# A change to a kernel

A Trainium2 kernel in raw Bass for eight cores. Each change is traced through the code before it is run; then its result is given, and at the end why.

## The inputs

From the reference program:

~~~python
D_MODEL = 1024
BATCH = 1
SEQ = 1024
DEPTH = 1
N_META = 16
BLOCK_Q = 128
HEAD_DIM = 64
N_HEADS_DIFF = 8
DIFF_V_DIM = 2 * HEAD_DIM
D_QK_DIFF = 2 * N_HEADS_DIFF * HEAD_DIM
D_DIFF = N_HEADS_DIFF * DIFF_V_DIM
N_HEADS_SB = 16
D_SB = N_HEADS_SB * HEAD_DIM
D_FF = 4 * D_MODEL
ROPE_THETA = 10000.0
EPS = 1e-6
IN_SIZES = [D_QK_DIFF, D_QK_DIFF, D_DIFF, D_SB, D_SB, D_SB, D_MODEL, D_MODEL]
D_IN = sum(IN_SIZES)
kernel_name = "hybrid_diffattn_stickbreaking_gated"
_drawn_inputs = setup_inputs
def setup_inputs(seed: int = 0) -> dict:
    key = jax.random.key(seed)
    ks = jax.random.split(key, 16)
    nrm = jax.random.normal
    f32 = jnp.float32
    return {
        "x": nrm(ks[0], (BATCH, SEQ, D_MODEL), f32),
        "meta_tokens": nrm(ks[1], (N_META, D_MODEL), f32),
        "norm_mix_g": 1.0 + 0.02 * nrm(ks[2], (DEPTH, D_MODEL), f32),
        "w_in": nrm(ks[3], (DEPTH, D_MODEL, D_IN), f32) * D_MODEL ** -0.5,
        "lambda_q1": 0.1 * nrm(ks[4], (DEPTH, HEAD_DIM), f32),
        "lambda_k1": 0.1 * nrm(ks[5], (DEPTH, HEAD_DIM), f32),
        "lambda_q2": 0.1 * nrm(ks[6], (DEPTH, HEAD_DIM), f32),
        "lambda_k2": 0.1 * nrm(ks[7], (DEPTH, HEAD_DIM), f32),
        "subln_g": 1.0 + 0.02 * nrm(ks[8], (DEPTH, DIFF_V_DIM), f32),
        "w_out_a": nrm(ks[9], (DEPTH, D_DIFF, D_MODEL), f32) * D_DIFF ** -0.5,
        "w_out_b": nrm(ks[10], (DEPTH, D_SB, D_MODEL), f32) * D_SB ** -0.5,
        "w_out": nrm(ks[11], (DEPTH, D_MODEL, D_MODEL), f32) * D_MODEL ** -0.5,
        "norm_mlp_g": 1.0 + 0.02 * nrm(ks[12], (DEPTH, D_MODEL), f32),
        "w_up": nrm(ks[13], (DEPTH, D_MODEL, D_FF), f32) * D_MODEL ** -0.5,
        "w_down": nrm(ks[14], (DEPTH, D_FF, D_MODEL), f32) * D_FF ** -0.5,
        "norm_final_g": 1.0 + 0.02 * nrm(ks[15], (D_MODEL,), f32),
    }
def setup_inputs(seed=0):
    import zlib
    import numpy as np
    out = dict(_drawn_inputs(seed))
    spreads = {}
    factors = {'norm_mix_g': 3.14,
     'lambda_k1': 4.285,
     'lambda_q2': 4.548,
     'subln_g': 18.262,
     'norm_mlp_g': 10.147,
     'norm_final_g': 22.929}
    for name, (base, spread) in spreads.items():
        noise = np.random.default_rng([zlib.crc32(name.encode()), seed]).standard_normal(out[name].shape)
        drawn = base * np.exp(spread * noise) if base else spread * noise
        out[name] = __import__('jax').numpy.asarray(drawn.astype(out[name].dtype))
    for name, factor in factors.items():
        out[name] = (out[name] * factor).astype(out[name].dtype)
    return out
~~~

## The kernel

This version passes the check below. Parts that the changes do not touch are left out, as marked.

~~~python
from contextlib import ExitStack
import itertools
import math
import numpy as np
import concourse.bass as bass
from concourse import mybir
F32 = mybir.dt.float32
F32R = mybir.dt.float32r
ALU = mybir.AluOpType
ACT = mybir.ActivationFunctionType
AXX = mybir.AxisListType.X
CORES = 8
P = 128
BANK = 512
D = 1024
KT = D // P
META = 16
LOW_AT = 32
SEQ = 1024
L = META + SEQ
ROWS = SEQ // CORES
HD = 64
UNITS = 8
D_FF = 4 * D
EPS = 1e-6
LAM_INIT = 0.8 - 0.6 * math.exp(-0.3 * 0)
SCALE = 1.0 / math.sqrt(HD)
NEG = -1.0e30
ROPE_THETA = 10000.0
K_CHUNKS = [(0, 352), (352, 344), (696, 344)]
KEY_TILES = SEQ // P + 1
TILE_GROUP = 3
GROUPS = KEY_TILES // TILE_GROUP
SLOT = KT * P
UNIT_SLOTS = 6
S_Q, S_KA, S_KB, S_V = 0, 2, 3, 4
GATE_PRODUCTS = 2 * D // BANK
GATE_SLOTS = 4
FIRST_GATE = UNITS * UNIT_SLOTS
N_SLOTS = FIRST_GATE + GATE_PRODUCTS * GATE_SLOTS
RAW, RING = 3, 4
GATE_RAW = RAW + 2
EARLY = 4
LOADS_BEHIND = {1: (0, 1), 3: (2,), 5: (3,)}
SPLITS_BEHIND = {0: (0, 1), 2: (2,), 3: (3,)}
FIRST_ORDER = (4, 5, 2, 3, 0, 1)
FIRST_PLACES = {4: 2, 5: 3}
SLOT_BEHIND = {4: 2, 5: 3, 6: 4, 7: 5, 8: 0, 9: 1}
FIRST_SLOTS = {i: n for n, i in enumerate(FIRST_ORDER)}
P_Q, P_KA, P_KB, P_V, PRODUCTS = 0, 1, 4, 7, 16
WIDE = 4 * BANK
RAW2, RING2 = 8, 4
HEADS = ("A0", "A1", "B0", "B1")
SCORE_BUF = {"A0": 0, "A1": 1, "B0": 2, "B1": 1}
REST_BUF = {"B0": 3, "B1": 4}
TURN_BUF = {"A": 0, "B0": 2, "B1": 1}
GATE_ITEMS = {
# ... lines 58 to 61 left out
LAST_VALUES = 13
PE_FIRST = {
# ... lines 64 to 67 left out
PE_SECOND = {
# ... lines 69 to 88 left out
PE_LATER = {
# ... lines 90 to 102 left out
    (15, 1): [("turn", "u", "A", 2), ("values", "u", "A", 1)],
}
def pe_table(u):
    return {0: PE_FIRST, 1: PE_SECOND}.get(u, PE_LATER)
def pe_items():
    for u in range(UNITS):
        for p in itertools.product(range(PRODUCTS), range(2)):
            for kind, whose, what, g in pe_table(u).get(p, []):
                yield u, p, kind, u if whose == "u" else u - 1, what, g
    for n, items in GATE_ITEMS.items():
        for kind, what, g in items:
            yield UNITS, (n, 1), kind, UNITS - 1, what, g
ITEMS = list(pe_items())
TURN_NO = {(w, x, g): n for n, (_, _, k, w, x, g) in enumerate([i for i in ITEMS if i[2] == "turn"])}
PROB_NO = {k: n for n, k in enumerate([k for k in TURN_NO if k[1] != "q"])}
VALUE_NO = {(w, x, g): n for n, (_, _, k, w, x, g) in enumerate([i for i in ITEMS if i[2] == "values"])}
FIRST_PRODUCTS = [P_V, P_V + 1, P_V + 2, P_KA, P_KB, P_V + 3, P_KA + 1, P_KB + 1, P_V + 4, P_KA + 2, P_KB + 2, P_V + 5, P_Q, *range(P_V + 6, PRODUCTS)]
TOKENS_FOR = {P_KA: 3, P_KB: 3, P_KA + 1: 6, P_KB + 1: 6, P_KA + 2: 8, P_KB + 2: 8, P_Q: KEY_TILES} | {P_V + t: t for t in range(KEY_TILES)}
TURN_BEHIND = {P_V: 2, P_V + 1: 3, P_V + 2: 4, P_KA: 5, P_KB: 6, P_V + 3: 7, P_KB + 1: 8, P_V + 4: 9}
ORDER = [(0, p) for p in FIRST_PRODUCTS] + [(u, p) for u in range(1, UNITS) for p in range(PRODUCTS)]
ORDER += [(UNITS, g) for g in range(GATE_PRODUCTS)]
PRODUCT_NO = {k: n for n, k in enumerate(ORDER)}
def key_col(t):
    return 0 if t == 0 else META + P * (t - 1)
def words(ap):
    return ap.bitcast(F32)
class Scratch:
    def __init__(self, nc):
        self.nc, self.ctx, self.used = nc, ExitStack(), []
    def __enter__(self):
        return self
    def __exit__(self, *a):
        if self.used and a[0] is None:
            self.nc.clear_and_free_semaphores(self.used)
            self.nc.all_engine_barrier()
        return self.ctx.__exit__(*a)
    def free_memory(self):
        self.ctx.close()
    def sb(self, name, shape, dt=F32):
        return self.ctx.enter_context(self.nc.sbuf_tensor(name, shape, dt))
    def sem(self, name):
        self.used.append(self.nc.alloc_semaphore(name))
        return self.used[-1]
    def sems(self, name, n):
        return [self.sem(f"{name}{i}") for i in range(n)]
class RowSlots:
    def __init__(self, s, first_low, first_raw, table_high, first_high, gates, raws, ob):
        def stacks(x):
            return [x[:, 2 * b:2 * b + 2, :].rearrange("p h c -> p (h c)")[:, 0:WIDE] for b in range(2)]
        self.gates = [gates[:, g, :] for g in range(2)]
        self.high = [table_high[:, :, :].rearrange("p t c -> p (t c)")[:, 0:WIDE], first_high[:, :]]
        self.low = stacks(first_low)
        self.first_raw, self.raw = stacks(first_raw), [raws[:, i, :] for i in range(RAW2 - 2)]
        self.ob = [ob[:, i, 0:D] for i in (0, 3)]
        self.first_loaded, self.raw_loaded = s.sems("f_first_loaded", 2), s.sems("f_raw_loaded", RAW2)
        self.hi_done, self.lo_done = s.sem("f_w_hi_done"), s.sem("f_w_lo_done")
        self.ob_hi_done, self.ob_lo_done = s.sem("f_ob_hi_done"), s.sem("f_ob_lo_done")
        self.x_loaded = s.sem("f_x_loaded")
    def place(self, n):
        return self.first_raw[n] if n < 2 else self.raw[(n - 2) % RAW2]
    def sem(self, n):
        return self.first_loaded[n] if n < 2 else self.raw_loaded[(n - 2) % RAW2]
    def loaded(self, n):
        return self.sem(n), 16 if n < 2 else 16 * ((n - 2) // RAW2 + 1)
def stage_attend(nc, block, s, ps, a, hn_hi, hn_lo, outs, o_ssum, o_gain, tables_at, k_all, att, x_rows, minus_half, ident, rows):
    cos, sin = tables_at[:, 0, :], tables_at[:, 1, :]
    hq_hi, hq_lo = s.sb("hq_hi", [P, KT, ROWS], F32R), s.sb("hq_lo", [P, KT, ROWS], F32R)
    w_raw = s.sb("w_raw", [P, RAW, SLOT])
    w_hi, w_lo = s.sb("w_hi", [P, RING, SLOT], F32R), s.sb("w_lo", [P, RING, SLOT], F32R)
    k_stack = [[k_all[:, 2 * b + h, :] for h in range(2)] for b in range(2)]
    rope = s.sb("rope", [P, 4, K_CHUNKS[0][1]])
    mask = s.sb("mask", [P, L + 1])
    v = s.sb("v", [P, KEY_TILES, 4, 2, HD], F32R)
    at = s.sb("at", [P, 2, 2, TILE_GROUP * P], F32R)
    q_twice = s.sb("q_twice", [P, 4, 2, HD])
    cos_q, sin_q = s.sb("cos_q", [P, HD]), s.sb("sin_q", [P, HD])
    qt_hi, qt_lo = s.sb("qt_hi", [P, 4 * P], F32R), s.sb("qt_lo", [P, 4 * P], F32R)
    o_part = s.sb("o_part", [P, 2, P])
    q_raw, q_sin = (o_part[:, i, :].rearrange("p (h c) -> p h c", h=2) for i in range(2))
    ones = s.sb("ones", [P, 1])
    mx, neg_max, z_sum = s.sb("mx", [P, 2]), s.sb("neg_max", [P, 2]), s.sb("z_sum", [P, 2])
    z_inv, z_coef = s.sb("z_inv", [P, 2]), s.sb("z_coef", [P, 1])
    n_ssum, n_rstd = s.sb("n_ssum", [P, KEY_TILES + 1]), s.sb("n_rstd", [P, KEY_TILES + 1])
    lam_in = s.sb("lam_in", [P, 4, HD])
    lam_s, neg_lam = s.sb("lam_s", [P, 8]), s.sb("neg_lam", [P, 1])
    x_loaded, g_loaded, squared = s.sems("x_loaded", KEY_TILES + 1), s.sem("g_loaded"), s.sem("squared")
    mean_eps, rooted = s.sem("mean_eps"), s.sem("rooted")
    scaled, n_turned = s.sem("scaled"), s.sem("n_turned")
    n_hi_done, n_lo_done = s.sem("n_hi_done"), s.sem("n_lo_done")
    ident_zeroed, ident_made, zeroed = s.sem("ident_zeroed"), s.sem("ident_made"), s.sem("zeroed")
    tables, q_tables, lam_loaded = s.sem("tables"), s.sem("q_tables"), s.sem("lam_loaded")
    lam_step, lam_exp = s.sem("lam_step"), s.sem("lam_exp")
    w_loaded = s.sems("w_loaded", GATE_RAW)
    w_hi_done, w_lo_done, w_used = s.sem("w_hi_done"), s.sem("w_lo_done"), s.sem("w_used")
    q_done, ka_done, kb_done, v_done = s.sem("q_done"), s.sem("ka_done"), s.sem("kb_done"), s.sem("v_done")
    q_copied, ka_copied = s.sem("q_copied"), s.sem("ka_copied")
    q_step, q_roped = s.sem("q_step"), s.sem("q_roped")
    swapped = s.sems("swapped", 2)
    sin_done, cos_done, ka_added = s.sem("sin_done"), s.sem("cos_done"), s.sem("ka_added")
    ka_hi_done, ka_lo_done = s.sem("ka_hi_done"), s.sem("ka_lo_done")
    kb_hi_done, kb_lo_done = s.sem("kb_hi_done"), s.sem("kb_lo_done")
    v_hi_done, v_lo_done = s.sem("v_hi_done"), s.sem("v_lo_done")
    meta_stacked, meta_shifted, meta_summed = s.sem("meta_stacked"), s.sem("meta_shifted"), s.sem("meta_summed")
    scored, masked, maxed, shifted = s.sem("scored"), s.sem("masked"), s.sem("maxed"), s.sem("shifted")
    exped, z_inverted, z_coefed, mixed = s.sem("exped"), s.sem("z_inverted"), s.sem("z_coefed"), s.sem("mixed")
    split_b, scanned, taken = s.sem("split_b"), s.sem("scanned"), s.sem("taken")
    turned, t_hi_done, t_lo_done = s.sem("turned"), s.sem("t_hi_done"), s.sem("t_lo_done")
    valued, o_parted, o_summed, o_squared = s.sem("valued"), s.sem("o_parted"), s.sem("o_summed"), s.sem("o_squared")
    b_folded, b_shifted, b_summed = s.sem("b_folded"), s.sem("b_shifted"), s.sem("b_summed")
    gate_done, gate_copied = s.sem("gate_done"), s.sem("gate_copied")
    S_BANKS, T_BANK, O_BANK = (4, 5, 6), 3, 7
    N_BANKS = ((6, 7), (4, 5))
# ... lines 215 to 221 left out
    def norm_place(t):
        return (0, ROWS) if t == "q" else (0, META) if t == "meta" else (META + t * P, P)
    def normed(n, low, half):
        t = norm_tiles[n]
        c0, m = norm_place(t)
        return ((hq_hi, hq_lo) if t == "q" else (hn_hi, hn_lo))[low][:, half * 4:half * 4 + 4, c0:c0 + m]
    def product_no(u, p):
        return PRODUCT_NO[u, p]
    def slot_no(u, i):
        return UNIT_SLOTS * u + (i if u else FIRST_SLOTS[i])
    def raw(n):
        at, before = (n % RAW, 0) if n < FIRST_GATE else ((n - FIRST_GATE) % GATE_RAW, FIRST_GATE)
        count = (n - before) // (GATE_RAW if before else RAW) + 1 + (before // RAW if at < RAW else 0)
        place = w_raw[:, at, :] if at < RAW else (rope[:, :, :].rearrange("p a c -> p (a c)"), mask)[at - RAW][:, 0:SLOT]
        return place, w_loaded[at], 16 * count
    def place(n):
        return FIRST_PLACES.get(n, n % RING)
    def slot_used(n):
        if n >= FIRST_GATE:
            g, i = divmod(n - FIRST_GATE, GATE_SLOTS)
            return (gate_done, g + 1) if i == GATE_SLOTS - 1 else (w_used, 2 * UNITS + (GATE_SLOTS - 1) * g + i + 1)
        u, i = divmod(n, UNIT_SLOTS)
        if u == 0:
            i = FIRST_ORDER[i]
        return {S_Q: (w_used, 2 * u + 1), S_Q + 1: (q_done, u + 1), S_KA: (ka_done, 3 * u + 3), S_KB: (kb_done, 3 * u + 3),
                S_V: (w_used, 2 * u + 2), S_V + 1: (v_done, KEY_TILES * (u + 1))}[i]
    def head_a(x):
        return ps[:, O_BANK, 0:2 * P].rearrange("p (h x c) -> p h x c", h=2, x=2)[:, :, x, :]
    def fold_place(h):
        return junk[:, (2 * h) * P:(2 * h + 1) * P], junk[0:HD, (2 * h + 1) * P:(2 * h + 2) * P]
    def value_sums(u, t):
        return meta_sum if u and t == 0 else ps[0:META if t == 0 else P, product_no(u, P_V + t) % 3, 0:2 * P]
    def hi(slot, k, n):
        return w_hi[:, place(slot), k * n:(k + 1) * n]
    def lo(slot, k, n):
        return w_lo[:, place(slot), k * n:(k + 1) * n]
    def rotate_queries(engine, u):
        s2 = sin_q[:, :].rearrange("p (x c) -> p x c", x=2)
# ... lines 260 to 269 left out
    def _(sp):
        def load_x(n):
            t = norm_tiles[n]
            src = a["x_rows"] if t == "q" else a["meta_tokens"] if t == "meta" else a["x"][t * P:(t + 1) * P, :]
            sp.dma_start(x_bufs[n][0:norm_place(t)[1], :], src).then_inc(x_loaded[n], 16)
        def load_w(n):
# ... lines 276 to 281 left out
            elif n >= RAW:
                sp.wait_ge(w_lo_done, n + 1 - (GATE_RAW if n >= FIRST_GATE + RAW else RAW))
            sp.dma_start(raw(n)[0], a["w_units"][FIRST_ORDER[n] if n < UNIT_SLOTS else n]).then_inc(raw(n)[1], 16)
        load_x(1)
# ... lines 286 to 304 left out
        def swap(u, c):
            j, n = 3 * u + c, K_CHUNKS[c][1]
            sp.wait_ge(ka_copied, j + 1)
            for q in range(4):
                o, i = 32 * q, 32 * (q ^ 1)
                sp.dma_start(rope[o:o + 32, 2 + j % 2, 0:n], rope[i:i + 32, j % 2, 0:n]).then_inc(swapped[j % 2], 16)
# ... lines 311 to 329 left out
        def load_row_slot(n):
            sp.dma_start(rows.place(n), a["w_rows"][n]).then_inc(rows.sem(n), 16)
        for n in range(FIRST_GATE + 3, N_SLOTS):
            load_w(n)
# ... lines 334 to 343 left out
    def _(pe):
# ... lines 345 to 370 left out
        def queries(u, half):
            out = ps[:, product_no(u, P_Q) % 3, 0:2 * P]
            slot = slot_no(u, S_Q) + half
            pe.wait_ge(w_lo_done, slot + 1)
            for k in range(4 * half, 4 * half + 4):
                x_hi, x_lo = hq_hi[:, k, :], hq_lo[:, k, :]
# ... lines 377 to 380 left out
        def gate_slot(n):
# ... lines 382 to 384 left out
            out, slot = ps[:, product_no(UNITS, g) % 3, :], FIRST_GATE + n
            pe.wait_ge(w_lo_done, slot + 1)
            for j in range(2):
                k = 2 * i + j
# ... lines 389 to 393 left out
        def keys(u, b, c, half):
# ... lines 395 to 397 left out
            if c == 0:
                pe.wait_ge(w_lo_done, slot + 1)
            for k in range(4 * half, 4 * half + 4):
                x_hi, x_lo = hn_hi[:, k, k0:k0 + n], hn_lo[:, k, k0:k0 + n]
# ... lines 402 to 406 left out
        def values(u, t, half):
# ... lines 408 to 410 left out
            if t == 0:
                pe.wait_ge(w_lo_done, slot + 1)
            if u == 1 and t == 0 and half == 0:
                pe.wait_ge(meta_stacked, 2)
# ... lines 415 to 523 left out
    def _(act):
        def square(n):
            m = norm_place(norm_tiles[n])[1]
            act.wait_ge(x_loaded[n], 16)
            if n:
                act.wait_ge(squared, n)
            act.activation(junk[0:m, :], x_bufs[n][0:m, :], ACT.Square, accum_out=n_ssum[0:m, n:n + 1]).then_inc(squared, 1)
        def tokens_high(n):
            m = norm_place(norm_tiles[n])[1]
            for half in range(2):
                act.wait_ge(n_turned, 2 * n + half + 1)
                act.activation(normed(n, 0, half),
                               ps[:, N_BANKS[n % 2][half], :].rearrange("p (k c) -> p k c", c=P)[:, :, 0:m],
                               ACT.Copy).then_inc(n_hi_done, 1)
        def split(n):
            if n >= N_SLOTS:
                return
            act.wait_ge(*raw(n)[1:])
            if n >= RING:
                act.wait_ge(*slot_used(SLOT_BEHIND.get(n, n - RING)))
            act.activation(w_hi[:, place(n), :], raw(n)[0], ACT.Copy).then_inc(w_hi_done, 1)
        def copy_queries(u):
            act.wait_ge(q_done, u + 1)
# ... lines 547 to 553 left out
        def open_gates(g):
            act.wait_ge(gate_done, g + 1)
            act.wait_ge(ka_added, 3 * UNITS)
            dst = rows.gates[g // 2][:, (g % 2) * BANK:(g % 2 + 1) * BANK]
            act.activation(dst, ps[:, product_no(UNITS, g) % 3, :], ACT.Sigmoid).then_inc(gate_copied, 1)
        def copy_keys(u, c):
            j, n = 3 * u + c, K_CHUNKS[c][1]
            act.wait_ge(ka_done, j + 1)
            if j >= 2:
                act.wait_ge(ka_lo_done, j - 1)
            act.activation(rope[:, j % 2, 0:n], ps[:, product_no(u, P_KA + c) % 3, 0:n], ACT.Copy).then_inc(ka_copied, 1)
        def keys_a_high(u, c):
            j, (k0, n) = 3 * u + c, K_CHUNKS[c]
            act.wait_ge(ka_added, j + 1)
            if u:
                act.wait_ge(scored, 3 * (len(HEADS) * (u - 1) + 2))
            act.activation(k_stack[0][0][0:HD, k0:k0 + n], rope[0:HD, j % 2, 0:n], ACT.Copy)
            act.activation(k_stack[0][1][HD:P, k0:k0 + n], rope[HD:P, j % 2, 0:n], ACT.Copy).then_inc(ka_hi_done, 1)
        def keys_b_high(u, c):
            j, (k0, n) = 3 * u + c, K_CHUNKS[c]
            act.wait_ge(kb_done, j + 1)
            if u:
                act.wait_ge(scored, 3 * len(HEADS) * u)
            bank = ps[:, product_no(u, P_KB + c) % 3, 0:n]
            act.activation(k_stack[1][0][0:HD, k0:k0 + n], bank[0:HD, :], ACT.Copy)
            act.activation(k_stack[1][1][HD:P, k0:k0 + n], bank[HD:P, :], ACT.Copy).then_inc(kb_hi_done, 1)
        def meta_shift(u):
            act.wait_ge(v_done, KEY_TILES * u + 1)
            if u > 1:
                act.wait_ge(meta_summed, u - 1)
            act.activation(meta_low, ps[LOW_AT:LOW_AT + META, product_no(u, P_V) % 3, 0:2 * P], ACT.Copy).then_inc(meta_shifted, 1)
# ... lines 585 to 606 left out
        def exp(u, h):
            act.wait_ge(shifted, 2 * u + h + 1)
            act.activation(att[:, h, :], att[:, h, :], ACT.Exp, bias=neg_max[:, h:h + 1],
                           accum_out=z_sum[:, h:h + 1]).then_inc(exped, 1)
        def sigmoids(u, head):
            z, rest = SCORE_BUF[head], REST_BUF[head]
            act.wait_ge(masked, 3 * (len(HEADS) * u + HEADS.index(head) + 1))
            if head == "B1" and u:
                act.wait_ge(taken, 2 * u)
            act.activation(att[:, rest, :], att[:, z, :], ACT.Sigmoid, scale=-1.0).then_inc(split_b, 1)
            act.wait_ge(split_b, 4 * u + (1 if head == "B0" else 3))
            act.activation(att[:, z, :], att[:, z, :], ACT.Sigmoid).then_inc(split_b, 1)
        def shift_b(u, h):
            whole, low = fold_place(h)
            act.wait_ge(b_folded, 2 * u + h + 1)
            if u:
                act.wait_ge(b_summed, 2 * (u - 1) + h + 1)
            act.activation(low, whole[HD:P, :], ACT.Copy).then_inc(b_shifted, 1)
        def out_part(u):
            act.wait_ge(b_folded, 2 * u + 2)
            act.wait_ge(q_roped, min(u + 2, UNITS))
            if u:
                act.wait_ge(o_summed, u)
            act.activation(o_part[:, 0, :].rearrange("p (h c) -> p h c", c=HD), head_a(1), ACT.Copy, scale=z_inv[:, 0:1]).then_inc(o_parted, 1)
# ... lines 631 to 643 left out
        def rows_high(n):
            act.wait_ge(*rows.loaded(n))
            if n == 0:
                act.wait_ge(ka_added, 3 * UNITS)
            else:
                act.wait_ge(v_done, KEY_TILES * UNITS)
            act.activation(rows.high[n], rows.place(n), ACT.Copy).then_inc(rows.hi_done, 1)
        def ob_high(g):
            act.wait_ge(b_summed, 8 * (g + 1))
            if g == 0:
                act.wait_ge(turned, TURN_NO[UNITS - 1, "A", GROUPS - 1] + 1)
            act.activation(rows.ob[0][:, g * BANK:(g + 1) * BANK], outs[:, 1, g * BANK:(g + 1) * BANK], ACT.Copy).then_inc(rows.ob_hi_done, 1)
        def out_square(u):
            act.wait_ge(o_summed, u + 1)
            act.activation(o_part[:, 0, :], outs[:, 0, u * P:(u + 1) * P], ACT.Square, accum_out=o_ssum[:, u:u + 1]).then_inc(o_squared, 1)
# ... lines 659 to 802 left out
    def _(dve):
        def scale(n):
            m = norm_place(norm_tiles[n])[1]
            dve.wait_ge(rooted, n + 1)
            dve.scalar_tensor_tensor(out=x_bufs[n][0:m, :], in0=x_bufs[n][0:m, :], scalar=n_rstd[0:m, n:n + 1],
                                     in1=gain[0:m, :], op0=ALU.mult, op1=ALU.mult).then_inc(scaled, 1)
        def tokens_low(n):
            m = norm_place(norm_tiles[n])[1]
            for half in range(2):
                dve.wait_ge(n_hi_done, 2 * n + half + 1)
                dve.tensor_tensor(normed(n, 1, half),
                                  ps[:, N_BANKS[n % 2][half], :].rearrange("p (k c) -> p k c", c=P)[:, :, 0:m],
                                  normed(n, 0, half), ALU.subtract).then_inc(n_lo_done, 1)
        def split(n):
            if n >= N_SLOTS:
                return
            dve.wait_ge(w_hi_done, n + 1)
            dve.tensor_tensor(w_lo[:, place(n), :], raw(n)[0], w_hi[:, place(n), :], ALU.subtract).then_inc(w_lo_done, 1)
        def times_cos(u, c):
            j, (k0, n) = 3 * u + c, K_CHUNKS[c]
            dve.wait_ge(swapped[j % 2], 64 * (j // 2 + 1))
            dve.tensor_tensor(rope[:, j % 2, 0:n], rope[:, j % 2, 0:n], cos[:, k0:k0 + n], ALU.mult).then_inc(cos_done, 1)
        def add_sin(u, c):
            j, n = 3 * u + c, K_CHUNKS[c][1]
            dve.wait_ge(sin_done, j + 1)
            dve.wait_ge(cos_done, j + 1)
            dve.tensor_tensor(rope[:, j % 2, 0:n], rope[:, j % 2, 0:n], rope[:, 2 + j % 2, 0:n], ALU.add).then_inc(ka_added, 1)
        def stack_low(b, src, k0, n):
            for h in range(2):
                own, other = slice(h * HD, (h + 1) * HD), slice((1 - h) * HD, (2 - h) * HD)
                stack = k_stack[b][h]
                last = dve.tensor_tensor(stack[other, k0:k0 + n], src[own, :], stack[own, k0:k0 + n], ALU.subtract)
            return last
        def keys_a_low(u, c):
            j, (k0, n) = 3 * u + c, K_CHUNKS[c]
            dve.wait_ge(ka_hi_done, j + 1)
            stack_low(0, rope[:, j % 2, 0:n], k0, n).then_inc(ka_lo_done, 1)
        def keys_b_low(u, c):
            j, (k0, n) = 3 * u + c, K_CHUNKS[c]
            dve.wait_ge(kb_hi_done, j + 1)
            stack_low(1, ps[:, product_no(u, P_KB + c) % 3, 0:n], k0, n).then_inc(kb_lo_done, 1)
        def meta_add(u):
            dve.wait_ge(meta_shifted, u)
            if u > 1:
                dve.wait_ge(v_hi_done, KEY_TILES * (u - 1) + 1)
                dve.wait_ge(v_lo_done, KEY_TILES * (u - 1) + 1)
            dve.tensor_tensor(meta_sum, ps[0:META, product_no(u, P_V) % 3, 0:2 * P], meta_low, ALU.add).then_inc(meta_summed, 1)
        def values_low(u, t):
            m = META if t == 0 else P
            dve.wait_ge(v_hi_done, KEY_TILES * u + t + 1)
            dve.tensor_tensor(v[0:m, t, :, 1, :], value_sums(u, t).rearrange("p (b c) -> p b c", c=HD),
                              v[0:m, t, :, 0, :], ALU.subtract).then_inc(v_lo_done, 1)
        def turned_low(u, what, g):
            dve.wait_ge(t_hi_done, TURN_NO[u, what, g] + 1)
            if what == "q":
                dve.tensor_tensor(qt_lo[:, :], ps[:, T_BANK, :], qt_hi[:, :], ALU.subtract).then_inc(t_lo_done, 1)
                return
            ring = PROB_NO[u, what, g] % 2
            dve.tensor_tensor(at[:, ring, 1, :], ps[:, T_BANK, 0:TILE_GROUP * P], at[:, ring, 0, :], ALU.subtract).then_inc(t_lo_done, 1)
        def add_mask(u, head):
            no, strict = len(HEADS) * u + HEADS.index(head), int(head[0] == "B")
            buf = SCORE_BUF[head]
            if u and head == "A1":
                dve.wait_ge(turned, TURN_NO[u - 1, "B1", GROUPS - 1] + 1)
            if u and head == "A0":
                dve.wait_ge(taken, 2 * u)
            if u and head == "B0":
                dve.wait_ge(turned, TURN_NO[u - 1, "B0", GROUPS - 1] + 1)
            if head == "B1":
                dve.wait_ge(mixed, u + 1)
            for c, (k0, n) in enumerate(K_CHUNKS):
                dve.wait_ge(scored, 3 * no + c + 1)
                dve.scalar_tensor_tensor(out=att[:, buf, k0:k0 + n], in0=ps[:, S_BANKS[c], 0:n], scalar=SCALE,
                                         in1=mask[:, strict + k0:strict + k0 + n], op0=ALU.mult, op1=ALU.add).then_inc(masked, 1)
        def row_max(u, h):
            dve.wait_ge(masked, 3 * (len(HEADS) * u + h + 1))
            dve.reduce_max(mx[:, h:h + 1], att[:, h, :], AXX).then_inc(maxed, 1)
            dve.wait_ge(maxed, 2 * u + h + 1)
            dve.tensor_scalar(neg_max[:, h:h + 1], mx[:, h:h + 1], -1.0, None, ALU.mult).then_inc(shifted, 1)
        def mix(u):
            dve.wait_ge(exped, 2 * u + 2)
            dve.reciprocal(z_inv[:, :], z_sum[:, :]).then_inc(z_inverted, 1)
            dve.wait_ge(z_inverted, u + 1)
            dve.tensor_scalar(z_coef[:, :], z_inv[:, 1:2], z_sum[:, 0:1], neg_lam[:, 0:1], ALU.mult, ALU.mult).then_inc(z_coefed, 1)
            dve.wait_ge(z_coefed, u + 1)
            dve.scalar_tensor_tensor(out=att[:, 0, :], in0=att[:, 1, :], scalar=z_coef[:, 0:1], in1=att[:, 0, :],
                                     op0=ALU.mult, op1=ALU.add).then_inc(mixed, 1)
        def scan(u, head):
            no = 2 * u + (0 if head == "B0" else 1)
            dve.wait_ge(split_b, 2 * no + 2)
            r = att[:, REST_BUF[head], :][:, ::-1]
            dve.tensor_tensor_scan(r, r, ones[:, 0:1].broadcast_to([P, L]), 1.0, ALU.mult, ALU.mult).then_inc(scanned, 1)
        def out_sum(u):
            dve.wait_ge(o_parted, u + 1)
            dve.scalar_tensor_tensor(out=outs[:, 0, u * P:(u + 1) * P].rearrange("p (h c) -> p h c", c=HD), in0=head_a(0), scalar=z_inv[:, 0:1],
                                     in1=o_part[:, 0, :].rearrange("p (h c) -> p h c", c=HD), op0=ALU.mult, op1=ALU.add).then_inc(o_summed, 1)
        def fold_b(u, h):
            whole, _ = fold_place(h)
            dve.wait_ge(valued, VALUE_NO[u, f"B{h}", GROUPS - 1] + 1)
            if u:
                dve.wait_ge(b_shifted, 2 * (u - 1) + h + 1)
                dve.wait_ge(b_summed, 2 * (u - 1) + h + 1)
            dve.tensor_reduce(whole, ps[:, O_BANK, 2 * P:4 * P].rearrange("p (x c) -> p c x", x=2), AXX, ALU.add).then_inc(b_folded, 1)
        def rows_low(n):
            dve.wait_ge(rows.hi_done, n + 1)
            dve.tensor_tensor(rows.low[n], rows.place(n), rows.high[n], ALU.subtract).then_inc(rows.lo_done, 1)
        def ob_low(g):
            dve.wait_ge(rows.ob_hi_done, g + 1)
            if g == 0:
                dve.wait_ge(taken, 2 * UNITS - 1)
            dve.tensor_tensor(rows.ob[1][:, g * BANK:(g + 1) * BANK], outs[:, 1, g * BANK:(g + 1) * BANK], rows.ob[0][:, g * BANK:(g + 1) * BANK],
                              ALU.subtract).then_inc(rows.ob_lo_done, 1)
        def sum_b(u, h):
            whole, low = fold_place(h)
            dve.wait_ge(b_shifted, 2 * u + h + 1)
            dve.tensor_tensor(outs[h * HD:(h + 1) * HD, 1, u * P:(u + 1) * P], whole[0:HD, :], low, ALU.add).then_inc(b_summed, 1)
        def values_phase(u):
            add_mask(u, "A1")
            row_max(u, 1)
            values_low(u, 2)
            values_low(u, 3)
            add_mask(u, "B0")
            values_low(u, 4)
            mix(u)
            values_low(u, 5)
            add_mask(u, "B1")
            scan(u, "B0")
            values_low(u, 6)
            turned_low(u, "A", 0)
            values_low(u, 7)
            if u == UNITS - 1:
                rows_low(0)
            turned_low(u, "A", 1)
            values_low(u, 8)
        dve.memset(ones[:, :], 1.0).then_inc(zeroed, 1)
        dve.memset(words(v[:, 0, :, :, :].rearrange("p h x c -> p (h x c)")), 0.0).then_inc(zeroed, 1)
        dve.memset(minus_half[:, :], -0.5).then_inc(zeroed, 1)
        dve.memset(words(meta_stack[:, :, :].rearrange("p k c -> p (k c)")), 0.0).then_inc(zeroed, 1)
        dve.wait_ge(g_loaded, 16)
        for n in range(len(norm_tiles)):
            scale(n)
            if n:
                tokens_low(n - 1)
                for slot in SPLITS_BEHIND.get(n - 1, ()):
                    split(slot)
            if 3 <= n <= 5:
                values_low(0, n - 3)
            elif n == 7:
                keys_b_low(0, 0)
                values_low(0, 3)
            elif n == 8:
                dve.wait_ge(tables, 4 * 16)
                dve.tensor_scalar(o_gain[:, :], o_gain[:, :], 1.0 - LAM_INIT, None, ALU.mult)
                dve.wait_ge(zeroed, 4)
                times_cos(0, 0)
                add_sin(0, 0)
            elif n == 9:
                keys_b_low(0, 1)
                keys_a_low(0, 0)
        tokens_low(9)
        values_low(0, 4)
        times_cos(0, 1)
        add_sin(0, 1)
        split(4)
        keys_a_low(0, 1)
        times_cos(0, 2)
        keys_b_low(0, 2)
        add_sin(0, 2)
        split(5)
        keys_a_low(0, 2)
        values_low(0, 5)
        dve.wait_ge(lam_loaded, 64)
        for n in range(2):
            dve.tensor_tensor(lam_in[:, 2 * n, :], lam_in[:, 2 * n, :], lam_in[:, 2 * n + 1, :], ALU.mult).then_inc(lam_step, 1)
            dve.wait_ge(lam_step, 2 * n + 1)
            dve.reduce_sum(lam_s[:, n:n + 1], lam_in[:, 2 * n, :], AXX).then_inc(lam_step, 1)
        dve.wait_ge(lam_exp, 1)
        dve.tensor_scalar(lam_s[:, 4:5], lam_s[:, 2:3], LAM_INIT, None, ALU.add).then_inc(lam_step, 1)
        dve.wait_ge(lam_step, 5)
        dve.tensor_tensor(neg_lam[:, :], lam_s[:, 3:4], lam_s[:, 4:5], ALU.subtract).then_inc(lam_step, 1)
        dve.wait_ge(lam_step, 6)
        dve.wait_ge(q_tables, 2 * 16)
        rotate_queries(dve, 0)
        split(slot_no(1, S_Q))
        values_low(0, 6)
        turned_low(0, "q", 0)
        split(slot_no(1, S_Q + 1))
# ... lines 990 to 1047 left out
            split(first + S_V)
            turned_low(w, "B0", 1)
            times_cos(u, 0)
            turned_low(u, "q", 0)
            add_sin(u, 0)
            split(first + S_V + 1)
            keys_a_low(u, 0)
            turned_low(w, "B0", 2)
            times_cos(u, 1)
            add_sin(u, 1)
            split(first + UNIT_SLOTS)
            turned_low(w, "B1", 0)
            fold_b(w, 0)
            keys_a_low(u, 1)
            keys_b_low(u, 0)
            times_cos(u, 2)
            add_sin(u, 2)
            sum_b(w, 0)
            turned_low(w, "B1", 1)
            keys_b_low(u, 1)
            keys_a_low(u, 2)
            keys_b_low(u, 2)
            turned_low(w, "B1", 2)
            split(first + UNIT_SLOTS + 1)
            add_mask(u, "A0")
            meta_add(u)
            row_max(u, 0)
            fold_b(w, 1)
            values_low(u, 0)
            values_low(u, 1)
            out_sum(w)
            sum_b(w, 1)
            values_phase(u)
        w, first = UNITS - 1, FIRST_GATE
        turned_low(w, "A", 2)
        split(first + 2)
        split(first + 3)
        for n in range(N_SLOTS - FIRST_GATE):
            if n == 7:
                fold_b(w, 0)
            for kind, what, group in GATE_ITEMS.get(n, []):
                if kind == "turn":
                    turned_low(w, what, group)
            if n == 0:
                scan(w, "B1")
            split(first + n + RING)
            if n == 6:
                ob_low(0)
            if n == 8:
                sum_b(w, 0)
            if n == LAST_VALUES:
                fold_b(w, 1)
                out_sum(w)
            if n == LAST_VALUES + 1:
                sum_b(w, 1)
                rows_low(1)
                ob_low(1)
    @block.gpsimd
    def _(pool):
        def rstd(n):
            m = norm_place(norm_tiles[n])[1]
            pool.wait_ge(squared, n + 1)
            pool.tensor_scalar(n_ssum[0:m, n:n + 1], n_ssum[0:m, n:n + 1], 1.0 / D, EPS, ALU.mult, ALU.add).then_inc(mean_eps, 1)
            pool.wait_ge(mean_eps, n + 1)
            pool.tensor_tensor(n_rstd[0:m, n:n + 1], n_ssum[0:m, n:n + 1], minus_half[0:m, 0:1], ALU.pow).then_inc(rooted, 1)
        def times_sin(u, c):
            j, (k0, n) = 3 * u + c, K_CHUNKS[c]
            pool.wait_ge(swapped[j % 2], 64 * (j // 2 + 1))
            pool.tensor_tensor(rope[:, 2 + j % 2, 0:n], rope[:, 2 + j % 2, 0:n], sin[:, k0:k0 + n], ALU.mult).then_inc(sin_done, 1)
        def take(u, head):
            z, rest = SCORE_BUF[head], REST_BUF[head]
            pool.wait_ge(scanned, 2 * u + (1 if head == "B0" else 2))
            pool.tensor_tensor(att[:, z, 0:L - 1], att[:, z, 0:L - 1], att[:, rest, 1:L], ALU.mult).then_inc(taken, 1)
        pool.memset(ident[:, :], 0.0).then_inc(ident_zeroed, 1)
        pool.wait_ge(ident_zeroed, 1)
        pool.affine_select(out=ident[:, :], in_=ident[:, :], pattern=[[-1, P]], compare_op=ALU.not_equal,
                           fill=1.0, base=0, channel_multiplier=1).then_inc(ident_made, 1)
        pool.wait_ge(zeroed, 3)
        for n in range(len(norm_tiles) - 1):
            rstd(n)
        pool.wait_ge(tables, 4 * 16)
        times_sin(0, 0)
        rstd(len(norm_tiles) - 1)
        times_sin(0, 1)
        times_sin(0, 2)
        pool.wait_ge(q_tables, 2 * 16)
        rotate_queries(pool, 1)
        times_sin(1, 0)
        take(0, "B0")
        times_sin(1, 1)
        take(0, "B1")
        times_sin(1, 2)
        take(1, "B0")
        for u in range(2, UNITS + 1):
            if u < UNITS:
                rotate_queries(pool, u)
            take(u - 1, "B1")
            if u < UNITS:
                for c in range(len(K_CHUNKS)):
                    times_sin(u, c)
                take(u, "B0")
    return gate_done, gate_copied, masked, o_squared, t_lo_done
def stage_finish(nc, block, s, ps, a, outs, o_ssum, o_gain, x_rows, minus_half, ident, rows, attended, out, stored):
    gate_done, gate_copied, masked, o_squared, last_lo_done = attended
    gates = rows.gates
    FC = D_FF // BANK
    def halves(x, g):
        return [("half", x, g, 0), ("half", x, g, 1)]
    def turn_of(x, g):
        return [("turn", x, g, 0)]
    steps = halves("ub", 0) + [("half", "ub", 1, 0)] + turn_of("oa", 0) + turn_of("oa", 1) + [("half", "ub", 1, 1)] + halves("ua", 0)
    steps += [("half", "ua", 1, 0)] + turn_of("m", 0) + [("half", "ua", 1, 1), ("half", "wo", 0, 0)] + turn_of("m", 1)
    steps += [("half", "wo", 1, 0), ("half", "wo", 0, 1), ("front", "wo", 1, 1)] + turn_of("hm", 0) + [("half", "wo", 1, 1)]
    steps += [("front", "up", 0, 0)] + turn_of("hm", 1) + [("half", "up", 0, 0), ("half", "up", 1, 0), ("half", "up", 0, 1), ("half", "up", 1, 1)]
    steps += [("half", "up", 2, 0)] + turn_of("r", 0) + [("half", "up", 2, 1)]
    for f in range(1, FC):
        steps += halves("up", f + 1) if 1 < f < FC - 1 else []
        steps += [("half", "dn", f - 1, 0)] + turn_of("r", f) + [("half", "dn", f - 1, 1)]
    steps += halves("dn", FC - 1)
    fronts = {t[1:] for t in steps if t[0] == "front"}
    turn_no = {t[1:3]: n for n, t in enumerate([t for t in steps if t[0] == "turn"])}
    using = [t[1:] for t in steps if t[0] == "half"]
    slot_of = {t: n for n, t in enumerate(using)}
    product_no = {t[:2]: n for n, t in enumerate([t for t in using if t[0] != "dn" and t[2] == 0])}
    N = len(using)
    ROWS_OF = {"ub": "ob", "ua": "oa", "wo": "m", "up": "hm"}
    T_BANKS, D_BANKS = (4, 5), (6, 7)
    w_hi, w_lo = s.sb("f_hi", [P, RING2 - 2, WIDE], F32R), s.sb("f_lo", [P, RING2 - 2, WIDE], F32R)
    more_raw = s.sb("f_raw", [P, 2, WIDE])
    last_gain, gain = s.sb("f_last_gain", [P, D]), s.sb("f_gain", [P, D])
    merged = s.sb("f_merged", [P, D])
    high = rows.high + [w_hi[:, i, :] for i in range(2)]
    low = rows.low + [w_lo[:, i, :] for i in range(2)]
    rows.raw.extend(more_raw[:, i, :] for i in range(2))
    o_mean, o_rstd = s.sb("f_o_mean", [P, UNITS]), s.sb("f_o_rstd", [P, UNITS])
    y = merged
    ssum, rstd = s.sb("f_ssum", [P, 2]), s.sb("f_rstd", [P, 2])
    relu, r = s.sb("f_relu", [P, 2, BANK]), s.sb("f_r", [P, 2, BANK])
    gated = r[:, 0, :]
    wide = {x: [s.sb(f"f_{x}t{i}", [P, n * P], F32R) for i in range(2)] for x, n in (("oa", KT), ("r", KT))}
    wide["ob"] = wide["m"] = rows.ob
    wide["hm"] = wide["oa"]
    w_hi_done, w_lo_done, w_used = rows.hi_done, rows.lo_done, s.sem("f_w_used")
    gain_loaded, last_gain_loaded = s.sem("f_gain_loaded"), s.sem("f_last_gain_loaded")
    o_meaned, o_inverted, o_normed = s.sem("f_o_meaned"), s.sem("f_o_inverted"), s.sem("f_o_normed")
    ob_lo_done = rows.ob_lo_done
    turned, hi_done, lo_done = s.sem("f_turned"), s.sem("f_hi_done"), s.sem("f_lo_done")
    done, emptied = s.sem("f_done"), s.sem("f_emptied")
    merged_done, added, relued = s.sem("f_merged_done"), s.sem("f_added"), s.sem("f_relued")
    squared, meaned, rooted, inverted, normed = (s.sem("f_squared"), s.sem("f_meaned"), s.sem("f_rooted"),
                                                 s.sem("f_inverted"), s.sem("f_normed"))
    source = {"oa": outs[:, 0, :], "m": merged[:, :], "hm": y[:, :]}
    slot_used, count = [], 0
    def splits_behind(at):
        if at + 1 < len(steps) and steps[at + 1][0] == "turn":
            return []
        first = at
        while steps[first][0] == "turn":
            first -= 1
        if steps[first][0] == "front":
            return []
        return [slot_of[steps[first][1:]] + RING2]
    for x, g, i in using:
        last = x != "dn" and i == 1
        count += not last
        slot_used.append((done, product_no[x, g] + 1) if last else (w_used, count))
    wo = slot_of["wo", 0, 0] + RING2
    LOW_SPLITS = {("ub", 0, 1): (), ("oa", 1, 0): (5, 6), ("ua", 0, 0): (), ("ua", 0, 1): (8,), ("m", 0, 0): (9,), ("ua", 1, 1): (10,),
                  ("m", 1, 0): (11, 12), ("wo", 1, 0): (), ("wo", 0, 1): (wo + 1,), ("wo", 1, 1): (wo + 2,), ("up", 0, 0): (wo + 3, wo + 4)}
    def high_part(n):
        return high[n % RING2]
    def low_part(n):
        return low[n % RING2]
    def split_done(n):
        return w_lo_done, n + 1
    def turned_rows(x, g, i):
        c = g % 2 * BANK
        return wide[x][i][:, c:c + BANK]
    @block.sync
    def _(sp):
        def load_w(n):
            if n >= RAW2 + 2:
                sp.wait_ge(*split_done(n - RAW2))
            sp.dma_start(rows.place(n), a["w_rows"][n]).then_inc(rows.sem(n), 16)
        sp.wait_ge(gate_done, GATE_PRODUCTS)
        for n in range(RAW2, N):
            load_w(n)
            if n == RAW2 + 1:
                sp.dma_start(gain[:, :], a["norm_mlp_g"].broadcast_to([P, D])).then_inc(gain_loaded, 16)
        sp.dma_start(last_gain[:, :], a["norm_final_g"].broadcast_to([P, D])).then_inc(last_gain_loaded, 16)
        for half in range(2):
            c = slice(half * BANK, (half + 1) * BANK)
            sp.wait_ge(normed, half + 3)
            sp.dma_start(out[:, c], y[:, c]).then_inc(stored, 16)
        sp.wait_ge(stored, 32)
    @block.tensor
    def _(pe):
        def turn(x, g):
            no = turn_no[x, g]
            if no >= 2:
                pe.wait_ge(lo_done, no - 1)
            else:
                pe.wait_ge(masked, 3 * len(HEADS) * UNITS)
            if x == "oa":
                pe.wait_ge(o_normed, 1)
            elif x == "m":
                pe.wait_ge(merged_done, g + 1)
            elif x == "hm":
                pe.wait_ge(normed, g + 1)
            elif x == "r":
                pe.wait_ge(emptied, product_no["up", g] + 1)
            src = r[:, g % 2, :] if x == "r" else source[x][:, g * BANK:(g + 1) * BANK]
            for i in range(4):
                mm = pe.transpose(ps[:, T_BANKS[no % 2], i * P:(i + 1) * P], src[:, i * P:(i + 1) * P], ident[:, :])
            mm.then_inc(turned, 1)
        def half(x, g, i, tiles4):
            slot = slot_of[x, g, i]
            x_high, x_low = high_part(slot), low_part(slot)
            if x == "dn":
                bank, rows, tiles = ps[:, D_BANKS[i], :], "r", g
                first, last = g == 0, g == FC - 1
            else:
                bank, rows, tiles = ps[:, product_no[x, g] % 4, :], ROWS_OF[x], i
                first, last = i == 0, i == 1
                if first and product_no[x, g] >= 4:
                    pe.wait_ge(emptied, product_no[x, g] - 3)
                elif first and product_no[x, g] == 3:
                    pe.wait_ge(last_lo_done, len(TURN_NO))
                elif first:
                    pe.wait_ge(gate_copied, 2 + product_no[x, g])
            if x == "ub" and g == 0:
                pe.wait_ge(ob_lo_done, tiles + 1)
            elif g == 0 or x == "dn" or rows == "hm":
                pe.wait_ge(lo_done, turn_no[rows, tiles] + 1)
            if slot == slot_of["dn", 0, 0]:
                pe.wait_ge(squared, 1)
            pe.wait_ge(*split_done(slot))
            x_hi, x_lo = turned_rows(rows, tiles, 0), turned_rows(rows, tiles, 1)
            for k in tiles4:
                kc, wc = slice(k * P, (k + 1) * P), slice(k * BANK, (k + 1) * BANK)
                pe.matmul(bank, x_hi[:, kc], x_low[:, wc], start=(first and k == 0), stop=False)
                pe.matmul(bank, x_lo[:, kc], x_high[:, wc], start=False, stop=False)
                mm = pe.matmul(bank, x_hi[:, kc], x_high[:, wc], start=False, stop=(last and k == 3))
            if tiles4[-1] == 3:
                mm.then_inc(slot_used[slot][0], 1)
        for kind, x, g, i in steps:
            if kind == "turn":
                turn(x, g)
            elif kind == "front":
                half(x, g, i, (0, 1))
            else:
                half(x, g, i, (2, 3) if (x, g, i) in fronts else (0, 1, 2, 3))
    @block.scalar
    def _(act):
        def split(n):
            if n >= N:
                return
            act.wait_ge(*rows.loaded(n))
            if n >= RING2:
                act.wait_ge(*slot_used[n - RING2])
            else:
                act.wait_ge(gate_done, GATE_PRODUCTS)
            act.activation(high_part(n), rows.place(n), ACT.Copy).then_inc(w_hi_done, 1)
        def high(x, g):
            no, dst = turn_no[x, g], turned_rows(x, g, 0)
            act.wait_ge(turned, no + 1)
            if x == "m":
                act.wait_ge(done, product_no["ub", 1] + 1)
            if x == "hm":
                act.wait_ge(done, product_no["ua", 1] + 1)
            if x == "r" and g >= 2:
                act.wait_ge(*slot_used[slot_of["dn", g - 2, 1]])
            if x == "oa":
                act.activation(dst, ps[:, T_BANKS[no % 2], :], ACT.Copy, scale=o_gain[:, 0:1]).then_inc(hi_done, 1)
            else:
                act.activation(dst, ps[:, T_BANKS[no % 2], :], ACT.Copy).then_inc(hi_done, 1)
        def row_norm(n):
            act.wait_ge(added, 2 * n + 2)
            junk = ps[:, 6 - 6 * n:8 - 6 * n, :].rearrange("p b c -> p (b c)")
            if n:
                act.wait_ge(emptied, len(product_no))
            act.activation(junk, x_rows[:, :], ACT.Square, accum_out=ssum[:, n:n + 1]).then_inc(squared, 1)
        def rectify(f):
            no = product_no["up", f]
            act.wait_ge(done, no + 1)
            if f >= 2:
                act.wait_ge(emptied, no - 1)
            if f == 0:
                act.wait_ge(inverted, 1)
            act.activation(relu[:, f % 2, :], ps[:, no % 4, :], ACT.Relu, scale=rstd[:, 0:1]).then_inc(relued, 1)
        for n in range(2, RING2):
            split(n)
        for at, (kind, x, g, i) in enumerate(steps):
            if kind == "front":
                continue
            if kind == "turn":
                high(x, g)
                if x == "hm" and g == 1:
                    row_norm(0)
            elif x == "up" and i == 1:
                rectify(g)
            for n in splits_behind(at):
                split(n)
        row_norm(1)
    @block.vector
    def _(dve):
        def split(n):
            if n >= N:
                return
            dve.wait_ge(w_hi_done, n + 1)
            dve.tensor_tensor(low_part(n), rows.place(n), high_part(n), ALU.subtract).then_inc(w_lo_done, 1)
        def low(x, g):
            no, dst, hi = turn_no[x, g], turned_rows(x, g, 1), turned_rows(x, g, 0)
            dve.wait_ge(hi_done, no + 1)
            if x == "oa":
                dve.scalar_tensor_tensor(out=dst, in0=ps[:, T_BANKS[no % 2], :], scalar=o_gain[:, 0:1], in1=hi,
                                         op0=ALU.mult, op1=ALU.subtract).then_inc(lo_done, 1)
            else:
                dve.tensor_tensor(dst, ps[:, T_BANKS[no % 2], :], hi, ALU.subtract).then_inc(lo_done, 1)
        def empty(x, g):
            no = product_no[x, g]
# ... lines 1369 to 1394 left out
        def row_mean(n):
            dve.wait_ge(squared, n + 1)
            dve.tensor_scalar(ssum[:, n:n + 1], ssum[:, n:n + 1], 1.0 / D, EPS, ALU.mult, ALU.add).then_inc(meaned, 1)
        def row_inverse(n, of):
            dve.reciprocal(rstd[:, n:n + 1], of[:, n:n + 1]).then_inc(inverted, 1)
        def row_scale(n, row_gain, c):
            dve.scalar_tensor_tensor(out=y[:, c], in0=x_rows[:, c], scalar=rstd[:, n:n + 1], in1=row_gain[:, c],
                                     op0=ALU.mult, op1=ALU.mult).then_inc(normed, 1)
# ... lines 1403 to 1407 left out
        for at, (kind, x, g, i) in enumerate(steps):
            if kind == "front":
                continue
            if kind == "turn":
                low(x, g)
                if x == "hm" and g == 1:
                    row_mean(0)
# ... lines 1415 to 1430 left out
    @block.gpsimd
    def _(pool):
        pool.wait_ge(o_squared, UNITS)
        pool.tensor_scalar(o_mean[:, :], o_ssum[:, :], 1.0 / P, EPS, ALU.mult, ALU.add).then_inc(o_meaned, 1)
        pool.wait_ge(o_meaned, 1)
        pool.tensor_tensor(o_rstd[:, :], o_mean[:, :], minus_half[:, :], ALU.pow).then_inc(o_inverted, 1)
        pool.wait_ge(meaned, 2)
        pool.tensor_tensor(rstd[:, 1:2], ssum[:, 1:2], minus_half[:, 0:1], ALU.pow).then_inc(rooted, 1)
def build(nc, a, out):
    with ExitStack() as keep, Scratch(nc) as s:
        def kept(name, shape, dt=F32):
            return keep.enter_context(nc.sbuf_tensor(name, shape, dt))
        ps = keep.enter_context(nc.psum_tensor("banks", [P, 8, BANK], F32))
# ... lines 1444 to 1446 left out
        with ExitStack() as first:
            tables = first.enter_context(nc.sbuf_tensor("tables", [P, 2, L], F32))
        table_high = kept("table_high", [P, 2, L], F32R)
        with ExitStack() as first:
            first_raw = first.enter_context(nc.sbuf_tensor("first_raw", [P, 4, L], F32))
        k_all = kept("k_stack", [P, 4, L], F32R)
        with ExitStack() as first:
            att = first.enter_context(nc.sbuf_tensor("att", [P, 5, L], F32))
        ob = kept("ob", [P, 5, L], F32R)
        with ExitStack() as first:
            hn_hi, hn_lo = (first.enter_context(nc.sbuf_tensor(x, [P, KT, L], F32R)) for x in ("hn_hi", "hn_lo"))
        gates, first_high, raws = kept("gates", [P, 2, D]), kept("first_high", [P, WIDE], F32R), kept("raws", [P, RAW2 - 2, WIDE])
        kept("hn_rest", [P, 2 * KT * L - RAW2 * WIDE])
        rows = RowSlots(s, k_all, first_raw, table_high, first_high, gates, raws, ob)
# ... lines 1461 to 1464 left out
def rope_tables():
    inv = (np.float32(ROPE_THETA) ** (-np.arange(0, HD, 2, dtype=np.float32) / np.float32(HD))).astype(np.float32)
    ang = inv[:, None] * np.arange(L, dtype=np.float32)[None, :]
    cos, sin = np.cos(ang).astype(np.float32), np.sin(ang).astype(np.float32)
    return np.concatenate([cos] * 4, axis=0), np.concatenate([-sin, sin, -sin, sin], axis=0)
# ... lines 1470 to 1484 left out
    def wide(w, k0, c0):
        return w[k0 * P:(k0 + 4) * P, c0:c0 + BANK].reshape(4, P, BANK).transpose(1, 0, 2).reshape(P, WIDE)
    def product(w, c):
        return [wide(w, k0, c * BANK) for k0 in (0, 4)]
# ... lines 1489 to 1495 left out
def kernel(**inputs):
# ... lines 1497 to 1520 left out
    aps = {k[3:]: nc.dram_tensor(k, y.shape, F32, kind="ExternalInput").ap() for k, y in maps[0].items()}
    out = nc.dram_tensor("out_rows", (ROWS, D), F32, kind="ExternalOutput").ap()
# ... lines 1523 to 1526 left out
~~~

## The check

Each version is built for the chip and then run in the instruction-level simulator with its race detector on. The run must end, and the outputs must be finite and agree with the reference within bounds. A version can fail by a data race, a semaphore race, a deadlock, NaN or inf, wrong values, a read of memory that it has not written, or a refusal by the build. The simulator fills memory that was never written with NaN and refuses most reads of bytes that still belong to an earlier tile.

## Change 1, to the kernel above

~~~diff
--- before.py
+++ after.py
@@ -155,6 +155,7 @@
         self.first_raw, self.raw = stacks(first_raw), [raws[:, i, :] for i in range(RAW2 - 2)]
         self.ob = [ob[:, i, 0:D] for i in (0, 3)]
         self.first_loaded, self.raw_loaded = s.sems("f_first_loaded", 2), s.sems("f_raw_loaded", RAW2)
+        self.first_lo_done = s.sem("f_first_lo_done")
         self.hi_done, self.lo_done = s.sem("f_w_hi_done"), s.sem("f_w_lo_done")
         self.ob_hi_done, self.ob_lo_done = s.sem("f_ob_hi_done"), s.sem("f_ob_lo_done")
         self.x_loaded = s.sem("f_x_loaded")
@@ -903,9 +904,6 @@
                 dve.wait_ge(b_shifted, 2 * (u - 1) + h + 1)
                 dve.wait_ge(b_summed, 2 * (u - 1) + h + 1)
             dve.tensor_reduce(whole, ps[:, O_BANK, 2 * P:4 * P].rearrange("p (x c) -> p c x", x=2), AXX, ALU.add).then_inc(b_folded, 1)
-        def rows_low(n):
-            dve.wait_ge(rows.hi_done, n + 1)
-            dve.tensor_tensor(rows.low[n], rows.place(n), rows.high[n], ALU.subtract).then_inc(rows.lo_done, 1)
         def ob_low(g):
             dve.wait_ge(rows.ob_hi_done, g + 1)
             if g == 0:
@@ -930,8 +928,6 @@
             values_low(u, 6)
             turned_low(u, "A", 0)
             values_low(u, 7)
-            if u == UNITS - 1:
-                rows_low(0)
             turned_low(u, "A", 1)
             values_low(u, 8)
         dve.memset(ones[:, :], 1.0).then_inc(zeroed, 1)
@@ -1100,7 +1096,6 @@
                 out_sum(w)
             if n == LAST_VALUES + 1:
                 sum_b(w, 1)
-                rows_low(1)
                 ob_low(1)
     @block.gpsimd
     def _(pool):
@@ -1118,6 +1113,9 @@
             z, rest = SCORE_BUF[head], REST_BUF[head]
             pool.wait_ge(scanned, 2 * u + (1 if head == "B0" else 2))
             pool.tensor_tensor(att[:, z, 0:L - 1], att[:, z, 0:L - 1], att[:, rest, 1:L], ALU.mult).then_inc(taken, 1)
+        def rows_low(n):
+            pool.wait_ge(rows.hi_done, n + 1)
+            pool.tensor_tensor(rows.low[n], rows.place(n), rows.high[n], ALU.subtract).then_inc(rows.first_lo_done, 1)
         pool.memset(ident[:, :], 0.0).then_inc(ident_zeroed, 1)
         pool.wait_ge(ident_zeroed, 1)
         pool.affine_select(out=ident[:, :], in_=ident[:, :], pattern=[[-1, P]], compare_op=ALU.not_equal,
@@ -1146,6 +1144,9 @@
                 for c in range(len(K_CHUNKS)):
                     times_sin(u, c)
                 take(u, "B0")
+            if u == UNITS - 1:
+                rows_low(0)
+        rows_low(1)
     return gate_done, gate_copied, masked, o_squared, t_lo_done
 def stage_finish(nc, block, s, ps, a, outs, o_ssum, o_gain, x_rows, minus_half, ident, rows, attended, out, stored):
     gate_done, gate_copied, masked, o_squared, last_lo_done = attended
@@ -1219,7 +1220,7 @@
     def low_part(n):
         return low[n % RING2]
     def split_done(n):
-        return w_lo_done, n + 1
+        return (rows.first_lo_done, n + 1) if n < 2 else (w_lo_done, n - 1)
     def turned_rows(x, g, i):
         c = g % 2 * BANK
         return wide[x][i][:, c:c + BANK]
~~~

### Trace

1. The hunks in order.
   - `RowSlots.__init__` gains the semaphore `first_lo_done`.
   - The vector engine loses `rows_low` (wait `hi_done` n+1; write `rows.low[n]`; increment `lo_done`), with its call (0) in `values_phase(7)` and its call (1) before `ob_low(1)`.
   - Pool gains the same `rows_low`, incrementing `rows.first_lo_done`. Call (0) follows `take(7, "B0")` and call (1) ends the stage.
   - `split_done(n)` returns `(first_lo_done, n + 1)` for n < 2, else `(w_lo_done, n - 1)`.

2. New operands. `rows.low[0]` is `k_all[:, 0:2, :]` flattened and cut to 2048 of 2080 columns, F32R. `rows.place(0)` is a view of `first_raw`, and `rows.high[0]` is one of `table_high`. `rows.high[1]` is `first_high`. All are SBUF on partitions 0-127, so the Trainium skill's rule that GpSimd has no PSUM access is not touched. Subtract over F32 and F32R is the same form as the vector instruction. The Trainium skill does not say that Pool refuses F32R output; this remains a small doubt about the build.

3. Does Pool overwrite keys still being read? `low[0]` covers `k_stack[0]`, which the unit 7 A scores read. On Pool, u = 7 runs `take(6,"B1")`, `times_sin` three times, then `take(7,"B0")`, which waits `scanned` >= 2*7+1 = 15. Scan 15 is `scan(7,"B0")`, which the vector engine issues after `add_mask(7,"A1")` and `add_mask(7,"B1")`. Those wait `scored` up to 3*(29+1) = 90 and 3*(31+1) = 96. So every unit 7 score matmul is complete before scan 15 increments, and Pool's write follows it.

4. `low[1]` covers `k_stack[1]`, read by the B scores. `rows_low(1)` follows `take(7,"B1")`, reached at u = 8, which waits `scanned` >= 16. The 96 scores were already ordered at 15. The earlier key writes by the scalar and vector engines precede the scores that consume them.

5. Reads on Pool. `rows_low(0)` waits `hi_done` >= 1, and `rows_high(0)` itself waits for its load and `ka_added` >= 24. `rows_low(1)` waits >= 2, and its producer waits `v_done` >= 72. The scalar engine alone increments `hi_done`, in strict FIFO, so values 1 and 2 name those two instructions even though later splits use the same semaphore.

6. Could Pool's wait hold up `take(7,"B1")` for ever? The scalar-engine calls to `rows_high` lie in omitted lines. However, the old vector wait for `hi_done` 1 stood in `values_phase(7)`, before `scan(w,"B1")` at n = 0. A passing program therefore cannot make `rows_high(0)` depend on scan 16 or on the take behind it. `rows_low(1)` stands after every take. The old wait for `hi_done` 2 stood at the end of the vector stage, ahead of the finish work, so `rows_high(1)` cannot need Pool's finish instructions through that queue. No cycle is visible.

7. Counts. The vector `split` of the finish stage starts at n = 2 and increments `w_lo_done` to 1; `split_done(2)` asks for 1. For n = 5 the value is 4, asked 4; for the last N-1 it is N-2, asked N-2. `load_w(10)` asks `split_done(2)`, hence 1, and slot 10 reuses raw place (10-2) % 8 = 0, slot 2's place. Slots 0 and 1 ask `first_lo_done` 1 and 2. Only Pool increments it, once per call; `rows_low(1)` waits for a later scalar increment but not for call (0)'s completion. Could the two come out of order across Q7 cores? Each core serves both instructions in sequence, so an instruction complete on all cores implies the earlier one is too.

8. Reuse of slot 0. At n = 4 the scalar split writes `high[0]` after `slot_used[0]`, signalled by matmuls that waited `first_lo_done` >= 1. The vector split then waits `hi_done` >= 5 before writing `low[0]`. Pool's reads and write precede both. Slot 1 runs the same chain with value 2.

9. Ordering lost with the removed vector blocks. The tensor engine used `w_lo_done` 1 and 2 also as proof of vector progress. `half("ub",0,tiles)` still waits `ob_lo_done` >= tiles+1. `ob_low(0)` at n = 6 follows the old `rows_low(0)`, and `ob_low(1)` directly follows the old `rows_low(1)`; coverage is no weaker. `ob_low` keeps its own waits on `ob_hi_done` and `taken` 15.

10. Memory life. `k_all`, `table_high`, `first_raw`'s rows and `first_high` are held for `RowSlots`, outside the scratch that the finish stage reuses, as far as the printed lines of `build` show. One extra semaphore brings the printed attend and row semaphores to about 96, with 19 more in finish, against the 256 on the core, of which some are reserved.

11. The riskiest access is Pool's write of `rows.low[0]` over the keys. It is closed by `pool.wait_ge(scanned, 2 * u + (1 if head == "B0" else 2))` at 15. The renumbering agrees at both ends. The remaining doubt is the omitted scalar lines and the F32R output on Pool. A pass is forecast.

Verdict before the run: it passes the check (chance of passing: 85 in 100).

### Result

The version passed the check. It also gave the right result on a Trainium2 chip.

## Why change 1 passed

A near version failed with a semaphore race:

~~~text
SemaphoreRace: DVE (I-8619) increments semaphore 112:f_w_lo_done from 2 to 3 and is not ordered after PE (I-7726)'s wait for it >= 2, which can be met by Pool (I-7626) (incremented it to 2) and also by this update: on hardware the wait may pass after either.
~~~

From that version to this one:

~~~diff
--- before.py
+++ after.py
@@ -156,4 +156,5 @@
         self.ob = [ob[:, i, 0:D] for i in (0, 3)]
         self.first_loaded, self.raw_loaded = s.sems("f_first_loaded", 2), s.sems("f_raw_loaded", RAW2)
+        self.first_lo_done = s.sem("f_first_lo_done")
         self.hi_done, self.lo_done = s.sem("f_w_hi_done"), s.sem("f_w_lo_done")
         self.ob_hi_done, self.ob_lo_done = s.sem("f_ob_hi_done"), s.sem("f_ob_lo_done")
@@ -1115,5 +1116,5 @@
         def rows_low(n):
             pool.wait_ge(rows.hi_done, n + 1)
-            pool.tensor_tensor(rows.low[n], rows.place(n), rows.high[n], ALU.subtract).then_inc(rows.lo_done, 1)
+            pool.tensor_tensor(rows.low[n], rows.place(n), rows.high[n], ALU.subtract).then_inc(rows.first_lo_done, 1)
         pool.memset(ident[:, :], 0.0).then_inc(ident_zeroed, 1)
         pool.wait_ge(ident_zeroed, 1)
@@ -1220,5 +1221,5 @@
         return low[n % RING2]
     def split_done(n):
-        return w_lo_done, n + 1
+        return (rows.first_lo_done, n + 1) if n < 2 else (w_lo_done, n - 1)
     def turned_rows(x, g, i):
         c = g % 2 * BANK
~~~

The place most likely to break is the completion count of the wide-slot low parts. Pool now writes slots 0 and 1, while the vector engine's finish `split` writes slots 2 onward. The near version let both engines increment `f_w_lo_done`. The message shows the consequence: a PE wait for >= 2 could be met by Pool's increment to 2 and also by DVE's increment from 2 to 3, which nothing orders after that wait. The vector `split(2)` itself waits only for `w_hi_done` >= 3. The scalar split behind that count waits for PE's gate products, but neither waits for Pool's `rows_low(1)` or for that PE wait.

Three lines that differ remove this. `self.first_lo_done = s.sem("f_first_lo_done")` gives Pool its own count. `rows_low` increments it. `split_done` returns `(rows.first_lo_done, n + 1) if n < 2 else (w_lo_done, n - 1)`. Slots 0 and 1 then wait for 1 and 2 on a semaphore that only Pool increments, and slots 2, 3, ... wait for 1, 2, ... on one that only DVE increments. In the kernel before the change, one in-order DVE queue made all increments, so value 2 meant slot 1.

Pool's write of `rows.low[0]`, into bytes that held keys, comes after the unit 7 scores through `take`'s `scanned` wait at 15. The deciding rule, that a wait must not be satisfiable by one increment and also, in its place, by another unordered one, comes from the message.

The trace in hindsight. The forecast was right. Step 7 decided it: Pool alone raises `first_lo_done`, and `(w_lo_done, n - 1)` gives 1 for slot 2 and 4 for slot 5, which recount correctly. Step 10 is wrong to list `first_raw` as held: its `with ExitStack() as first:` closes before `k_all = kept("k_stack", [P, 4, L], F32R)` takes the same size, so the two share bytes. Steps 3 and 11 therefore miss that the row load replaces the keys before Pool does, and that `rows_low` subtracts in place; the `scanned` order they found still holds. Step 7 checked the new counts without naming the race that a shared semaphore would cause. Steps 6 and 10 rested partly on left-out lines: the scalar engine's `rows_high` calls and parts of `build`. The result settles the open doubts of steps 2 and 6: the build accepts F32R output from Pool's subtract, and no cycle arises. The chip run also gave the right result.

To carry over. When part of a series of increments moves to another engine, check whether a wait on the shared semaphore can be met by either engine's unordered increments; if the semaphore is divided, recount every waiter on both sides of the division.
